# A change to a kernel

A Trainium2 kernel in Tile. Each change is traced through the code before it is run; then its result is given, and at the end why.

## The inputs

From the reference program:

~~~python
D_MODEL = 1024
BATCH = 1
SEQ = 2048
DEPTH = 2
GRID_W = 64
CTX_LEN = 256
EPS = 1e-6
NEG_INF = -1e30
f32 = jnp.float32
SSD_HEADS = 16
SSD_HEAD_DIM = 64
SSD_GROUPS = 2
SSD_STATE = 128
SSD_CONV = 5
SSD_CHUNK = 128
SSD_INNER = SSD_HEADS * SSD_HEAD_DIM
SSD_BC = SSD_GROUPS * SSD_STATE
SSD_XBC = SSD_INNER + 2 * SSD_BC
ATT_HEADS = 16
ATT_KV_HEADS = 4
ATT_HEAD_DIM = 64
WINDOW = 128
ATT_BLOCK = 128
ROPE_THETA = 10000.0
ATT_Q = ATT_HEADS * ATT_HEAD_DIM
ATT_KV = 2 * ATT_KV_HEADS * ATT_HEAD_DIM
EVEN_SPLITS = [SSD_INNER,
               SSD_INNER + SSD_XBC,
               SSD_INNER + SSD_XBC + 2 * SSD_HEADS,
               SSD_INNER + SSD_XBC + 2 * SSD_HEADS + ATT_Q,
               SSD_INNER + SSD_XBC + 2 * SSD_HEADS + ATT_Q + ATT_KV]
EVEN_IN = SSD_INNER + SSD_XBC + 2 * SSD_HEADS + ATT_Q + ATT_KV + ATT_Q
EVEN_OUT = SSD_INNER + ATT_Q
S5_WIDTH = 1024
S5_GROUP_CH = 16
S5_GROUPS = S5_WIDTH // S5_GROUP_CH
S5_STATE = 64
N_ODD = DEPTH // 2
~~~

The reference program's inputs, by name, type and shape:

~~~text
x: float32 [1, 2048, 1024]
c: float32 [1, 1024]
ctx: float32 [1, 256, 1024]
c_ctx: float32 [1024]
e_norm_w: float32 [1, 1024]
e_ada_w: float32 [1, 1024, 3072]
e_ada_b: float32 [1, 3072]
e_w_in: float32 [1, 1024, 5152]
e_conv_w: float32 [1, 5, 1536]
e_conv_b: float32 [1, 1536]
e_dt_bias: float32 [1, 2, 16]
e_a_log: float32 [1, 2, 16]
e_d_skip: float32 [1, 16]
e_ssd_norm_w: float32 [1, 1024]
e_sink: float32 [1, 16]
e_w_out: float32 [1, 2048, 1024]
o_norm_w: float32 [1, 1024]
o_ada_w: float32 [1, 1024, 3072]
o_ada_b: float32 [1, 3072]
o_w_in: float32 [1, 1024, 2048]
o_lam_re: float32 [1, 2, 64, 64]
o_lam_im: float32 [1, 2, 64, 64]
o_log_step: float32 [1, 2, 64]
o_b_re: float32 [1, 64, 64, 16]
o_b_im: float32 [1, 64, 64, 16]
o_c_re: float32 [1, 64, 16, 64]
o_c_im: float32 [1, 64, 16, 64]
o_d_skip: float32 [1, 1024]
o_glu_w: float32 [1, 1024, 1024]
o_glu_b: float32 [1, 1024]
o_w_out: float32 [1, 1024, 1024]
final_norm_w: float32 [1024]
~~~

## The kernel

This version passes the check below. Parts that the changes do not touch are left out, as marked.

~~~python
import numpy as np
from contextlib import ExitStack
import concourse.bass as bass
import concourse.tile as tile
from concourse import mybir
F32 = mybir.dt.float32
F32R = mybir.dt.float32r
BF = mybir.dt.bfloat16
I32 = mybir.dt.int32
AF = mybir.ActivationFunctionType
ALU = mybir.AluOpType
AX = mybir.AxisListType
PSUM = bass.MemoryType.PSUM
P = 128
D = 1024
GEN = 225.0
C0 = 4
PAUSE = 1
HR = 3
FW = 2.0
QL = 2
DTA = 5.0
AFT = 1.0
SY, TY, PY = 0.65, 0.45, 0.45
HOOKN = 19
SCP = 0.92
AH = 1
HL = 5.0
GD = 10.0
WGS = 2
KB = 4
RDQ = "A"
LEAD = 0.0
# ... lines 34 to 40 stand in the diff
NT = L // P
EPS = 1e-6
NH = 16
TT = 768
NEG = -1e30
def dap(t, off, dims):
    return bass.AP(tensor=t.tensor, offset=t.offset + off, ap=[list(d) for d in dims])
class Proj:
    def __init__(self, net, w, ld, xp, wp, pp, wb=3, lead=0.1, wbufs=None, sb=2):
        self.wb, self.lead, self.wbufs, self.sb = wb, lead, wbufs or wb, sb
        self.net, self.w_d, self.ld, self.xp, self.wp, self.pp = net, w, ld, xp, wp, pp
        self.X = {}
    def feat(self, *a, **k):
        return Feat(self, *a, **k)
    def tok(self, *a, **k):
        return Tok(self, *a, **k)
    def build(self, rows, ch):
        out = []
        if callable(rows):
            yield from rows(out)
        else:
            xp, bufs = self.xp(ch, self.X) if callable(self.xp) else (self.xp, 3)
            yield from self.net.xT_chunk(xp, self.pp, *rows, bufs, out)
        self.X[ch] = out[0]
    def stream(self, S, prep, hook=None, ahead_w=1, hold=0):
        rows, todo, ahead = {}, [c for c in S[0].chunks if c not in self.X], None
        def load():
            for ch in todo[:1 if hold and len(self.X) == 1 else 2]:
                if ch not in rows:
                    rows[ch] = prep(ch)
        def builds():
            while True:
                if not todo or len(self.X) == 3:
                    yield
                    continue
                load()
                ch = todo.pop(0)
                yield from self.build(rows.pop(ch), ch)
                load()
        bg = builds()
        K, small = self.wb, S[0].M < P
        for blk in S[:K + small]:
            blk.begin()
        if not K:
            for blk in S[:ahead_w]:
                blk.begin()
        for ci, ch in enumerate(S[0].chunks if K else ()):
            while ch not in self.X:
                next(bg)
                yield self.lead
            for n, blk in enumerate(S[:K]):
                if not small and ci + 1 == len(S[0].chunks) and n == 1:
                    S[K].begin()
                for _ in blk.chunk(ci, ch):
                    next(bg)
                yield blk.cost
        for n, blk in enumerate(S[:K]):
            blk.end()
            if hook:
                hook(n)
        for n, blk in enumerate(S):
            if n < K:
                continue
            for blk_ in S[n + 1:n + ahead_w + 1]:
                blk_.begin()
            if hook:
                hook(n)
            m = next((m for m in range(n + 1, len(S)) if S[m].chunks != blk.chunks), None)
            if m is not None and m != ahead and n >= hold - 3 and (m <= n + 2 or len(blk.chunks) < 3):
                ahead = m
                todo += [c for c in S[m].chunks if c not in self.X]
                load()
            last = n + 1 < len(S) and S[n + 1].chunks != blk.chunks
            for ci, ch in enumerate(blk.chunks):
                while ch not in self.X:
                    next(bg)
                for _ in blk.chunk(ci, ch):
                    if n >= hold:
                        next(bg)
                if last and ch not in S[n + 1].chunks:
# ... lines 121 to 134 left out
        (wh, wl), (xh, xl) = self.w, self.pj.X[ch]
        ps = self.pj.pp.tile([P, 256], F32, tag="mm", name="mm", bufs=2)
# ... lines 137 to 152 left out
            ps = self.pj.pp.tile([P, 256], F32, tag="mm", name="mm", bufs=2)
# ... lines 154 to 159 left out
class Net:
# ... lines 161 to 196 left out
    def weight(self, pool, src, shape, tag, bufs, dma=None, to=None, stage=None, sb=2, eng=None):
# ... lines 198 to 200 left out
        pool, bufs, th, tl = to or (pool, bufs, tag + "h", tag + "l")
        wh = pool.tile(shape, F32R, tag=th, name=tag + "h", bufs=bufs)
# ... lines 203 to 207 left out
        mm = self.nc.tensor.matmul
        mm(ps, lhsT=ah, rhs=bh, start=first, stop=False)
        mm(ps, lhsT=ah, rhs=bl, start=False, stop=False)
        mm(ps, lhsT=al, rhs=bh, start=False, stop=last)
# ... lines 212 to 268 left out
        th = c.tile([P, 8, 2], F32, name="cvt")
        nc.scalar.activation(th, cv, AF.Tanh, scale=0.5)
        nc.vector.memset(self.sv, 0.0)
        nc.vector.scalar_tensor_tensor(th, th, 1.0, cv, op0=ALU.add, op1=ALU.mult)
# ... lines 273 to 300 left out
        x = pool.tile([P, D], F32, name="xin", bufs=4)
# ... lines 302 to 330 left out
    def xT_chunk(self, pool, pp, xt, mod, bufs, out, tp=2):
# ... lines 332 to 349 left out
    def even_in(self):
        nc, i, tc = self.nc, self.i, self.tc
        with ExitStack() as st:
# ... lines 353 to 387 left out
                br = vq.tile([P, 256], F32, tag="tz", name="adab")
# ... lines 389 to 392 left out
                        w = wp.tile([P, D], F32, tag=("wh", "wl")[n % 2], name="adaw", bufs=3)
# ... lines 394 to 413 left out
            def stats(th):
                self.row_scale(xp, [(lambda t=t: self.x_load(xp, xsrc(6 * th + t))) for t in range(6)], rst[:, 6 * th:6 * th + 6])
# ... lines 416 to 459 left out
                tz = vq.tile([P, 256], F32, tag="tz", name="tz")
                nc.scalar.activation(tz, ps, AF.Tanh, scale=0.5)
                nc.vector.scalar_tensor_tensor(out, tz, 1.0, ps, op0=ALU.add, op1=ALU.mult)
            def conv_block(th, b):
# ... lines 464 to 470 left out
                    segs = [(0, 768 if th == 1 else 896, 0)]
                    end = 130 + 768
                n = sum(s[1] for s in segs)
                ntl = n // P
                tl0 = (0, 5, 11)[th]
                def evac(ci, ps):
                    if ci == 0:
                        R = o["R"] = vp.tile([P, 904], F32, name="cR")
                        if th == 0:
                            nc.gpsimd.memset(R[:, 0:2], 0.0)
                            nc.gpsimd.memset(R[:, 258:262], 0.0)
                        else:
                            nc.sync.dma_start(R[:, 0:130], self.carry_d[th - 1, b])
                        if th == 2:
                            nc.gpsimd.memset(R[:, end:end + 2], 0.0)
                    nc.scalar.activation(o["R"][:, put(ci):put(ci) + 256], ps, AF.Copy)
                def conv():
                    R = o["R"]
                    if th < 2:
                        nc.sync.dma_start(self.carry_d[th, b], R[:, end - 130:end])
                    acc = vp.tile([P, 896], F32, name="cA", bufs=1)
                    for (s, m, q) in segs:
                        nc.scalar.activation(acc[:, q:q + m], R[:, s:s + m], AF.Identity, bias=cbv[:, b:b + 1], scale=cw[:, b:b + 1])
                    for j in range(1, 5):
                        for (s, m, q) in segs:
                            nc.vector.scalar_tensor_tensor(acc[:, q:q + m], R[:, s + j:s + j + m], cw[:, 12 * j + b:12 * j + b + 1],
                                                           acc[:, q:q + m], op0=ALU.mult, op1=ALU.add)
                    tg = vq.tile([P, 896], F32, tag="cT", name="cT", bufs=2)
                    nc.scalar.activation(tg[:, :n], acc[:, :n], AF.Tanh)
                    nc.vector.scalar_tensor_tensor(tg[:, :n], tg[:, :n], 1.0, acc[:, :n], op0=ALU.add, op1=ALU.mult)
                    if b >= 8:
                        dst = self.bt_d if b < 10 else self.ct_d
                        nc.sync.dma_start(dst[(b % 2) * P:(b % 2 + 1) * P, tl0 * P:tl0 * P + n], tg[:, :n])
                    def tok():
                        dst, c0, wd = (self.xs_d, b * P, D) if b < 8 else (self.btok_d, (b - 8) * P, 256)
                        for q0 in range(0, ntl, 4):
                            m = min(4, ntl - q0)
                            ps = pp.tile([P, 4, P], F32, tag="tp", name="tp", bufs=2)
                            for q in range(m):
                                nc.tensor.transpose(ps[:, q, :], tg[:, (q0 + q) * P:(q0 + q + 1) * P], self.ident)
                            ev = vp.tile([P, 4, P], F32, tag="cE", name="cE")
                            nc.scalar.activation(ev[:, :m, :], ps[:, :m, :], AF.Copy)
                            nc.sync.dma_start(dap(dst, (tl0 + q0) * P * wd + c0, [[wd, P], [P * wd, m], [1, P]]), ev[:, :m, :])
                        if b == 7:
                            self.done.add(("xbc", th))
                    if b < 10:
                        self.after(12.0, tok)
                return pj.feat(1024 + b * P, evac, conv, chunks=thr(th))
            def rest_blocks(th):
                t0 = th * TT
                def zblk(zb):
                    def ez(t, ps):
                        if t % 2 == 0:
                            self._zt = vp.tile([P, 2, 256], F32, tag="cE", name="zt")
                        silu_out(ps, self._zt[:, t % 2, :])
                        if t % 2:
                            nc.sync.dma_start(dap(self.z_d, (t0 + (t - 1) * P) * D + zb * 256, [[D, P], [P * D, 2], [1, 256]]), self._zt)
                    return pj.tok(zb * 256, ez, (lambda: self.done.add(("z", th))) if zb == 3 else None, chunks=thr(th))
                def wide(col, dst, silu):
                    o = {}
                    def evac(ci, ps):
                        if ci == 0:
                            o["e"] = vq.tile([P, 896], F32, tag="cT", name="qev")[:, 0:TT]
                        if silu:
                            silu_out(ps, o["e"][:, ci * 256:ci * 256 + 256])
                        else:
                            nc.scalar.activation(o["e"][:, ci * 256:ci * 256 + 256], ps, AF.Copy)
                    return pj.feat(col, evac, lambda: nc.sync.dma_start(dst[:, t0:t0 + TT], o["e"]), chunks=thr(th))
                def evv(t, ps):
                    if t % 2 == 0:
                        self._zt = vp.tile([P, 2, 256], F32, tag="cE", name="zt")
                    nc.scalar.activation(self._zt[:, t % 2, :], ps, AF.Copy)
                    if t % 2:
                        nc.sync.dma_start(dap(self.v_d, (t0 + (t - 1) * P) * 256, [[256, P], [P * 256, 2], [1, 256]]), self._zt)
                R = [zblk(zb) for zb in range(4)]
                R += [wide(2592 + b * P, self.q_d[b * P:(b + 1) * P] if b < 8 else self.k_d[(b - 8) * P:(b - 7) * P], False)
                      for b in range(10)]
                R += [pj.tok(2592 + 1024 + 256, evv, chunks=thr(th))]
                R += [wide(4128 + b * P, self.g_d[b * P:(b + 1) * P], True) for b in range(8)]
                return R
            def sequence():
# ... lines 552 to 558 stand in the diff
                dT = [None]
                def evac(ci, ps):
                    if ci == 0:
                        dT[0] = vq.tile([P, 896], F32, tag="cT", name="dT")[0:32, 0:TT]
                    nc.scalar.activation(dT[0][:, ci * 256:ci * 256 + 256], ps[0:32, :], AF.Copy)
# ... lines 564 to 571 stand in the diff
                Q = []
                for c in range(NT):
                    yield ("wait", ("xbc", 0 if c < 5 else 1 if c < 11 else 2))
                    st = {}
                    for q in range(4):
                        self.ssd_fa(c, q, st)
                        Q.append((c, q, st))
                        if len(Q) > QL:
                            self.ssd_fb(*Q.pop(0))
                        yield FW
                for x in Q:
                    self.ssd_fb(*x)
                    yield FW
                for c in (1, 0) + tuple(range(17, 1, -1)):
                    if c > 1:
                        yield ("wait", ("z", c // 6))
                    for _ in self.ssd_ba(c):
                        yield 1
                yield ("wait", ("z", 0))
                for c in (1, 0):
                    self.ssd_gt()
                    self.ssd_gate(c, None)
                    yield 2
                self.ssd_gt()
            net = self
            self.gz = None
            self.add(stream2(), 74 * FW + 76, 3 * (13 * 7.8 + 3 * 5 * 5.2 + 18 * 7.8) - SSD_END, (("xbc", 2), SSD_SLOW))
            self.merge(stream1())
    clk = pe = 0.0
    def after(self, us, fn):
        self.due.append((self.clk + us, fn))
    def tick(self, us):
        self.clk += us
        while True:
            d = [x for x in self.due if x[0] <= self.clk]
            if not d:
                break
            x = min(d, key=lambda x: x[0])
            self.due.remove(x)
            x[1]()
    def flush(self):
        while self.due:
            self.tick(1.0)
    def add(self, g, n, span, slow=(None, 1.0)):
        x = [g, n, 0.0, None, span, slow]
        self.st.append(x)
        return x
    def turn(self, x):
        while x in self.st and x[2] > 0:
            if x[3] is not None:
                if self.pe < x[3][1] if x[3][0] == "until" else x[3] not in self.done:
                    x[2] = 0.0
                    return
                x[3] = None
            try:
                y = next(x[0])
            except StopIteration:
                self.st.remove(x)
                return
            if isinstance(y, tuple):
                x[3] = y if y[0] == "until" else y[1]
            else:
                self.pe += y
                x[2] -= y
                x[1] -= y
    def drain(self, x):
        while x in self.st:
            x[2] = 1.0
            self.turn(x)
    def merge(self, main):
        for y in main:
            self.tick(y)
            self.pe += y
            for x in list(self.st):
                if x is self.hold:
                    continue
                x[2] += y * (max(x[1], 0) / x[4] if x[4] > 0 else 9.0) * (x[5][1] if x[5][0] not in self.done else 1.0)
                x[4] -= y
                self.turn(x)
        self.flush()
# ... lines 652 to 685 left out
            pf = pp.tile([P, 6, 32], F32, tag="mm", name="mm", bufs=2)
# ... lines 687 to 772 left out
        rf = sp.tile(sh, F32, name="rf", bufs=2)
        rb = sp.tile(sh, F32, name="rb", bufs=2)
# ... lines 775 to 782 left out
        w2 = sp.tile(sh, F32, name="w2", bufs=3)
# ... lines 784 to 796 left out
            st["py"] = pp.tile([P, 8, 64], F32, tag="yd", name="yd")
        py = st["py"]
# ... lines 799 to 869 left out
    def attention(self):
# ... lines 871 to 873 left out
        with ExitStack() as st:
# ... lines 875 to 952 left out
            def score(qt, hk, h4):
# ... lines 954 to 960 left out
                ps = pp.tile([P, 1024], F32, tag="S", name="S", bufs=2)
# ... lines 962 to 996 left out
                th = wk.tile([P, 4, P], F32R, name="th", bufs=LAG + 1 + HOLD)
# ... lines 998 to 1014 left out
            def finish(qt):
# ... lines 1016 to 1022 left out
                def rest():
# ... lines 1024 to 1028 left out
                    if qt == ORDER[-1]:
                        nc.sync.dma_start(rb[0:NH], i["k_sel"].rearrange("p (a b) -> p a b", a=8))
                        pb = pp.tile([P, 8, P], F32, tag="S", name="rp", bufs=2)
# ... lines 1032 to 1190 left out
        row = lambda n: self.rp.tile([P, D], F32, tag="xin", name=n, bufs=4)
# ... lines 1192 to 1238 left out
                                           stage=lambda s: (self.rp.tile(s, F32, tag="xin", name="w3", bufs=4) if b else
                                                            wa.tile(s, F32, tag="x3", name="x3"))) for b in range(2)]
# ... lines 1241 to 1469 left out
    def odd_proj(self):
# ... lines 1471 to 1530 left out
            stage = lambda s: xp.tile(s, F32, tag="xin", name="w", bufs=4) if n == 2 else wa.tile(s, F32, tag="x3", name="x3")
# ... lines 1532 to 1558 left out
                tz = vp.tile([P, 256], F32, name="tz")
# ... lines 1560 to 1565 left out
        S = [ublk([0], b) for b in range(C0)] + [ublk([0, 1, 2], b) for b in range(C0, 8)] + [ublk([1, 2], b) for b in range(C0)]
        S += [ublk(ch, b) for ch in parts[1:3] for b in range(8)] + [gblk(ch, b) for ch in (parts[2], parts[1], parts[3]) for b in range(8)]
# ... lines 1568 to 1576 left out
        yield from pj.stream(S, prep, hook, 2, C0)
# ... lines 1578 to 1906 left out
~~~

## The check

Each version is built for the chip and then run in the instruction-level simulator with its race detector on. The run must end, and the outputs must be finite and agree with the reference within bounds. A version can fail by a data race, a semaphore race, a deadlock, NaN or inf, wrong values, a read of memory that it has not written, or a refusal by the build. The simulator fills memory that was never written with NaN and refuses most reads of bytes that still belong to an earlier tile. Tile gives a tile its slot at its first write; tiles of one tag take their slots in the order in which the code first writes them, while other ready work may be reordered; a deadlock over slots is found when the kernel is built. The race detector takes semaphore waits and drains, with what follows from them, as order. Queue order serves between TensorE's matmuls and transposes, except in the row-tile case below; on another engine it does not order a compute instruction's write after an earlier compute instruction's read, whatever the distance. It also counts as data races, when nothing orders them, two engines on one PSUM bank and 32-partition quadrant, reads included; two matmuls from different row tiles of one tiling mode into one bank and quadrant; and two Pool instructions in which different Q7 cores both read or both write the same 16 partitions, the cores being counted from each operand's start partition. A wait on an engine's compute instruction covers its earlier compute instructions. Most reads of SBUF or PSUM bytes last written under another tensor's name are refused, padding included.

## Change 1, to the kernel above

~~~diff
--- before.py
+++ after.py
@@ -34,7 +34,7 @@
 CTX = 5
 CF = 1.0
 SPAN2 = 460
-SSD_END, SSD_SLOW = 30.0, 0.8
+SSD_END, SSD_SLOW = 30.0, 0.6
 IN_SPAN, OUT_SPAN = 40.0, 240.0
 LC, LX = 256, 2048
 L = LC + LX
@@ -552,7 +552,9 @@
                 S = []
                 for th in range(3):
                     S += [dtblk(th)] + [conv_block(th, b) for b in (8, 9, 10, 11, 0, 1, 2, 3, 4, 5, 6, 7)]
-                for th in (2, 1, 0):
+                    if th == 0:
+                        S += rest_blocks(th)
+                for th in (2, 1):
                     S += rest_blocks(th)
                 return S
             def dtblk(th):
@@ -564,8 +566,8 @@
                 return pj.feat(2560, evac, lambda: self.after(DTA, lambda: self.dt_part(th, dT[0], dtb, ab, tri_x, ones)), M=32, chunks=thr(th),
                                to=(vq, 2, "tz", "tz") if th else (sp, 1, "cU", "cL"))
             def hook(n):
-                if n in (1, 14):
-                    stats(n // 13 + 1)
+                if n in (1, 37):
+                    stats(1 + n // 37)
             def stream1():
                 yield from pj.stream(sequence(), prep, hook, AH)
             def stream2():
~~~

### Trace

1. Hunks in order.
   - `SSD_SLOW` goes from 0.8 to 0.6. It alters only the pace at which `merge` emits `stream2`.
   - `sequence()` moves `rest_blocks(0)` in front of `dtblk(1)`. This touches the order in which the tags "tz", "cT", "cE" and PSUM "mm" are first written, the `X` chunks, and the `done` flags.
   - `hook` fires at 1 and 37 and calls `stats(1 + n // 37)`.

2. Indices. A conv group is 1 + 12 = 13 blocks and a rest group is 4 + 10 + 1 + 8 = 23. The old order put dt at 0, 13 and 26, with rests from 39. The new order is th0 0–12, rest0 13–35, `dtblk(1)` 36, conv1 37–48, `dtblk(2)` 49, conv2 50–61, rest2 62–84, rest1 85–107.

3. Do the hooks hit the right halves? n=1 gives `stats(1)`, and n=37 gives 1 + 1, so `stats(2)`. Look-ahead starts at `m <= n + 2` for three-chunk blocks: n=34 for th 1 (m=36) and n=47 for th 2 (m=49). Both stats precede their use.

4. Do the flags still come? ("z",0) is set earlier, while ("xbc",1) and ("xbc",2) come later. `stream2` may now stall before c=5. From about 101 µs to 421 µs it gains roughly 0.16 units per µs, some 50 units, against 40 for five chunks. The stall leaves two entries in `Q`. Their tiles already live across several stream1 steps at the ordinary pace, and the flag is set by stream1 alone, since `tok` of b == 7 runs from `tick`. The bodies of `ssd_fa` and `ssd_fb` are left out; nothing printed makes the stall fatal.

5. The "cT" tag (2 slots) across the new seams. From conv7 of th 0 into rest0, b=6 and b=7 have `tok` due 12 µs after their ends. Four z blocks, which use no "cT", come before the first `wide`, the same seam the old code had at 38→39. From rest0 into `dtblk(1)`, the last "qev" is read by its DMA in the finishing callback, then `dT` takes a slot. `dt_part` comes 5 µs later, before two further `tg` tiles are needed. No block here.

6. The "tz" tag. `dtblk` for th > 0 places its weights with `to=(vq, 2, "tz", "tz")`. In `weight`, `pool, bufs, th, tl = to` makes both the high and the low tile members of tag "tz", with two slots. `silu_out` also uses it: `tz = vq.tile([P, 256], F32, tag="tz", name="tz")`, written by the Tanh and read by the next instruction. Who writes "tz" between the weight load and the matmuls of `dtblk(1)`?

7. `stream` runs `for blk_ in S[n + 1:n + ahead_w + 1]: blk_.begin()` with `AH = 1`, before block n's own chunks. First trip on the th1 seam, old code: n=12 is conv b=7, then begin(13). Conv evacuates with `AF.Copy` and uses "cR", "cA" and "cT", never "tz". `dtblk(1)` then runs its matmuls and frees both slots. At n=25 the seam is conv b=7 again.

8. New code: n=35 is the last block of rest0, `wide(4128 + 7 * P, ..., True)`, whose `evac` calls `silu_out`. At its start begin(36) loads the `dtblk(1)` weights; their high and low tiles take both "tz" slots. The body of `begin` is left out, but its place ahead of the block and its use of `to` point to the weight load. Then chunk 0 of block 35 evacuates and its `tz` needs a slot.

9. What frees a slot? Release depends on all accessors of the weight tile, and those are block 36's matmuls, written after block 35. Can they run ahead? Tiles of one tag are first written in code order, so block 36's `mm` PSUM tiles (tag "mm", `bufs=2`) come after block 35's three. Those three are read by the `silu_out` instructions: Tanh writes `tz`, then `scalar_tensor_tensor` reads `ps`. `ps` 0 and 1 hold both banks until their silu completes, and `ps` 2 and block 36's tile must follow them.
   Cycle: `tz` of block 35 → release of the weight tiles → matmuls of block 36 → an "mm" slot → silu of block 35 → `tz`. The explicit bufs of 2 leaves no third slot.

10. Is the second seam better? n=48 is conv b=7 before `dtblk(2)`, so no "tz" user stands there. At rest2 and rest1 no dt block follows. Only n=35 is affected, and it is met on every schedule.

11. Weighing: hooks, flags and "cT" close. The slot cycle over "tz" at blocks 35 and 36 does not, and slot deadlocks are found at build. The forecast is a deadlock, the remaining doubt being the unprinted `begin`.

Verdict before the run: it deadlocks (chance of passing: 8 in 100).

### Result

The version deadlocked.

~~~text
DeadlockException: Deadlock detected!
Tile cR_5571 (needed by I-5572, InstDMACopy from kernel.py::483) is waiting for a slot of tag 'cR' (without tag= or offset=, a tile's tag is its name) of pool 'e1t' (bufs=2); all of that tag's slots are held by cR_5314, cR_5474.
Tile w2_5389 (needed by I-5391, InstTensorTensor from kernel.py::787) is waiting for a slot of tag 'w2' (without tag= or offset=, a tile's tag is its name) of pool 'e1s' (bufs=3); all of that tag's slots are held by w2_4743, w2_4903, w2_5119.
Tile rf_7102 (needed by I-7104, InstDMACopy from kernel.py::777) is waiting for a slot of tag 'rf' (without tag= or offset=, a tile's tag is its name) of pool 'e1s' (bufs=2); all of that tag's slots are held by rf_5380, rf_6981.
Tile tz_4983 (needed by I-4984, InstActivation from kernel.py::461) is waiting for a slot of tag 'tz' (without tag= or offset=, a tile's tag is its name) of pool 'e1v' (bufs=2); all of that tag's slots are held by wh_4953, wl_4955.
Tile w_5651 (needed by I-5652, InstDMACopy from kernel.py::200) is waiting for a slot of tag 'w' (without tag= or offset=, a tile's tag is its name) of pool 'e1w' (bufs=2); all of that tag's slots are held by w_5443, w_5540.
Tile rb_7400 (needed by I-7402, InstDMACopy from kernel.py::778) is waiting for a slot of tag 'rb' (without tag= or offset=, a tile's tag is its name) of pool 'e1s' (bufs=2); all of that tag's slots are held by rb_7103, rb_7243.
Tile mm_5044 (needed by I-5045, InstMatmult from kernel.py::209) is waiting for a slot of tag 'mm' (without tag= or offset=, a tile's tag is its name) of pool 'e1p' (bufs=2); all of that tag's slots are held by mm_4957, mm_4986.
Tile wh_5445 (needed by I-5446, InstActivation from kernel.py::203) is waiting for a slot of tag 'wh' (without tag= or offset=, a tile's tag is its name) of pool 'e1w' (bufs=3); all of that tag's slots are held by wh_4817, wh_5132, wh_5247.
[cut]
~~~

## Trying a fix

Steps 8 and 9 found it: `tz_4983` of block 35 waits on the `dtblk(1)` weights `wh_4953` and `wl_4955`, and `mm_5044` waits on `mm_4957` and `mm_4986`. The repair needs a block without `silu_out` before `dtblk(1)`; q/k blocks evacuate with `AF.Copy`, as the conv blocks do.

~~~diff
--- before.py
+++ after.py
@@ -544,8 +544,8 @@
                         nc.sync.dma_start(dap(self.v_d, (t0 + (t - 1) * P) * 256, [[256, P], [P * 256, 2], [1, 256]]), self._zt)
                 R = [zblk(zb) for zb in range(4)]
+                R += [wide(4128 + b * P, self.g_d[b * P:(b + 1) * P], True) for b in range(8)]
+                R += [pj.tok(2592 + 1024 + 256, evv, chunks=thr(th))]
                 R += [wide(2592 + b * P, self.q_d[b * P:(b + 1) * P] if b < 8 else self.k_d[(b - 8) * P:(b - 7) * P], False)
                       for b in range(10)]
-                R += [pj.tok(2592 + 1024 + 256, evv, chunks=thr(th))]
-                R += [wide(4128 + b * P, self.g_d[b * P:(b + 1) * P], True) for b in range(8)]
                 return R
             def sequence():
~~~

Block 35 becomes a k block, which uses "cT" and "mm" but never "tz", so `begin` of block 36 can hold both "tz" slots until its matmuls. The group keeps 23 blocks, so hooks and look-ahead stand, and no tile grows. The waits on `w2`, `rf` and `rb` belong to `stream2` and probably follow from the same cycle; the left-out bodies leave a risk that its stall before `("xbc", 1)` hides a second fault. Chance of passing: 79 in 100.

The patched version passed the check.

The run confirms that the patched order builds and passes; it was not run on a chip. The patch cures the slot cycle and adds no wait of its own. It keeps the early `rest_blocks(0)`, the pace 0.6 and both hooks. It gives up the old order within all three rest groups, although only th 0 needed it. The guess that the `stream2` waits followed from the cycle fits the pass. `dtblk(2)` already follows a conv block, so no second place needs mending.

## Why change 1 failed

The deciding rules are the check's: a tile takes its slot at its first write, and tiles of one tag are first written in code order. So block 35's third "mm" tile has to come before those of `dtblk(1)`, whose matmuls alone free the weights. Before the change a conv block, which uses no "tz", preceded each `dtblk` with th > 0, so the early weight load met no other writer of the tag.

On a chip. The build stops while the instructions are being ordered, so no program exists and nothing reaches a chip.

The trace in hindsight. The forecast of the trace was right, and steps 7 to 9 decided it. Recounted: 13 + 23 = 36 puts `dtblk(1)` at 36; 3 × 319.8 − 30 = 929.4, and 224 / 828 × 0.6 gives the 0.16 of step 4.

Step 8 inferred from left-out lines that `begin` loads the weights; wh_4953 and wl_4955, numbered before mm_4957, bear that out. Step 4 left the bodies of `ssd_fa` and `ssd_fb` open. The patched version keeps rest0 in front of `dtblk(1)`, the pace 0.6 and the hooks at 1 and 37, so that stall and the hook indices were harmless in it. Both "cT" seams of step 5 are still there, though with other blocks: the first `wide` after the z blocks is now a g block, and a k block now stands before `dtblk(1)`.

To carry over. When blocks are reordered in a stream that loads the next block's weights early, check whether those weights borrow a tag that the block now in front still writes. If they fill all its slots, follow their release: it deadlocks where the instructions that free them must wait, through any other tag, for the block in front. Here that was the shared PSUM tag.
